# A change to a kernel

A Trainium2 kernel in Tile. Each change is traced through the code before it is run; then its result is given, and at the end why.

## The inputs

From the reference program:

~~~python
D_MODEL = 1024
BATCH = 1
SEQ = 512
DEPTH = 2
DEC_BATCH = 8
DEC_SEQ = 8
PAST_LEN = 4096
PAGE_SIZE = 128
D_RNN = D_MODEL
N_RNN_BLOCKS = 16
RNN_BLOCK = D_RNN // N_RNN_BLOCKS
CONV_A_WIDTH = 4
C_LRU = 8.0
D_SC = D_MODEL
CONV_B_WIDTH = 3
PROJ_COLS = D_RNN + 3 * D_SC + 2 * D_MODEL
N_KEYS = 128
N_EXPERTS = N_KEYS * N_KEYS
PEER_HEADS = 8
D_KEY = 256
D_KEY_HALF = D_KEY // 2
TOPK = 16
PEER_BLOCK = 128
EPS = 1e-6
kernel_name = "hybrid_rglru_shortconv_peer_step"
_drawn_inputs = setup_inputs
def setup_inputs(seed: int = 0) -> dict:
    key = jax.random.key(seed)
    ks = jax.random.split(key, 32)
    D = D_MODEL
    f32 = jnp.float32
    def nrm(k, shape, s):
        return jax.random.normal(k, shape, f32) * s
    a0 = jax.random.uniform(ks[18], (DEPTH, D_RNN), f32, 0.9, 0.999)
    a_base = a0 ** (1.0 / C_LRU)
    rg_lambda = jnp.log(a_base) - jnp.log1p(-a_base)
    return {
        'x_prompt': nrm(ks[0], (BATCH, SEQ, D), 1.0),
        'x_sample': nrm(ks[1], (DEC_BATCH, DEC_SEQ, D), 1.0),
        'c_prompt': nrm(ks[2], (BATCH, D), 1.0),
        'c_sample': nrm(ks[3], (DEC_BATCH, D), 1.0),
        'state_conv_a': nrm(ks[4], (DEPTH, DEC_BATCH, CONV_A_WIDTH - 1, D_RNN), 1.0),
        'state_h': nrm(ks[5], (DEPTH, DEC_BATCH, D_RNN), 0.5),
        'state_conv_b': nrm(ks[6], (DEPTH, DEC_BATCH, CONV_B_WIDTH - 1, D_SC), 1.0),
        'w_ada': nrm(ks[7], (DEPTH, D, 6 * D), 0.5 * D ** -0.5),
        'b_ada': nrm(ks[8], (DEPTH, 6 * D), 0.02),
        'norm1': 1.0 + nrm(ks[9], (DEPTH, D), 0.02),
        'norm2': 1.0 + nrm(ks[10], (DEPTH, D), 0.02),
        'w_in': nrm(ks[11], (DEPTH, D, PROJ_COLS), D ** -0.5),
        'conv_a_w': nrm(ks[12], (DEPTH, CONV_A_WIDTH, D_RNN), CONV_A_WIDTH ** -0.5),
        'conv_a_b': nrm(ks[13], (DEPTH, D_RNN), 0.02),
        'rg_w_a': nrm(ks[14], (DEPTH, N_RNN_BLOCKS, RNN_BLOCK, RNN_BLOCK), RNN_BLOCK ** -0.5),
        'rg_b_a': nrm(ks[15], (DEPTH, D_RNN), 0.02),
        'rg_w_x': nrm(ks[16], (DEPTH, N_RNN_BLOCKS, RNN_BLOCK, RNN_BLOCK), RNN_BLOCK ** -0.5),
        'rg_b_x': nrm(ks[17], (DEPTH, D_RNN), 0.02),
        'rg_lambda': rg_lambda,
        'conv_b_w': nrm(ks[19], (DEPTH, CONV_B_WIDTH, D_SC), CONV_B_WIDTH ** -0.5),
        'w_out': nrm(ks[20], (DEPTH, D, D), D ** -0.5),
        'peer_w_q': nrm(ks[21], (DEPTH, D, PEER_HEADS * D_KEY), D ** -0.5),
        'peer_sub_keys': nrm(ks[22], (DEPTH, PEER_HEADS, 2, N_KEYS, D_KEY_HALF), D_KEY_HALF ** -0.5),
        'peer_u': nrm(ks[23], (DEPTH, N_EXPERTS, D), D ** -0.5),
        'peer_v': nrm(ks[24], (DEPTH, N_EXPERTS, D), 0.5 * PEER_HEADS ** -0.5),
        'final_norm': 1.0 + nrm(ks[25], (D,), 0.02),
    }
def setup_inputs(seed=0):
    import zlib
    import numpy as np
    out = dict(_drawn_inputs(seed))
    spreads = {}
    factors = {'norm2': 5.873, 'rg_b_a': 8.0, 'rg_b_x': 6.534, 'final_norm': 2.788}
    for name, (base, spread) in spreads.items():
        noise = np.random.default_rng([zlib.crc32(name.encode()), seed]).standard_normal(out[name].shape)
        drawn = base * np.exp(spread * noise) if base else spread * noise
        out[name] = __import__('jax').numpy.asarray(drawn.astype(out[name].dtype))
    for name, factor in factors.items():
        out[name] = (out[name] * factor).astype(out[name].dtype)
    return out
~~~

## The kernel

This version passes the check below. Parts that the changes do not touch are left out, as marked.

~~~python
import collections
from contextlib import ExitStack
import numpy as np
import concourse.bass as bass
import concourse.tile as tile
from concourse import mybir
from concourse.masks import make_identity
from concourse._compat import with_exitstack
F32 = mybir.dt.float32
F32R = mybir.dt.float32r
BF16 = mybir.dt.bfloat16
F16 = mybir.dt.float16
I32 = mybir.dt.int32
U32 = mybir.dt.uint32
AF = mybir.ActivationFunctionType
ALU = mybir.AluOpType
AX = mybir.AxisListType
P = 128
L = 2
D = 1024
KT = D // P
NP = 512
SB, ST = 8, 8
NS = SB * ST
T = NP + NS
HA = 256
PARTS = [(0, HA), (HA, NP)]
NSEQ = 1 + SB
NEXP = 16384
TD = 384
NT = TD // P
NG = (NP - TD) // 64
NA = 64
NS_ = NA - 16
GI = 8
NCH = TD // 16
EPS = 1e-6
NEG = -3.0e38
GS = 16384.0
LEN = [16 // (a + 1) for a in range(16)]
OFF = [sum(LEN[:a]) for a in range(16)]
NC = sum(LEN)
ROWSETS = [(0, 1), (1, 2), (2, 3), (3, 4), (4, 5), (5, 8), (8, 16)]
AHEAD = 2000
NB = 4
NOW = 0
TROW = 1
PACE = 0.8
NAT = 18
ONPE = (0, 256)
SQ = 4
X1, X2, X3 = 2, 3, 5
EARLY = 20000
BOTH = 5
UAHEAD = 1
RAWS, HIS = 6, 4
ROWS = 5
XTS = 3
WORK = 9
SIDE = (2.5, 3.0)
MPUMP, QRATE, ARATE, BPUMP = 2.5, 0.0, 0.35, (2.9, 1.0)
O_BADA, O_N1, O_N2, O_CAB, O_RBA, O_RBX, O_LAM, O_CAW, O_CBW, NV = 0, 48, 56, 64, 72, 80, 88, 96, 128, 152
@with_exitstack
def hybrid_step(ctx: ExitStack, tc: tile.TileContext, xT, cT, wada, vecs, fnorm, win, wout, wq, swin, swout, swq, subk,
                rgwa, rgwx, bufa, h0, bufb, uT, utab, vtab, o_y, o_ca, o_h, o_cb):
    nc = tc.nc
    V, S, G, PE, SY = nc.vector, nc.scalar, nc.gpsimd, nc.tensor, nc.sync
    cp = ctx.enter_context(tc.tile_pool(name="cp", bufs=1))
    st = ctx.enter_context(tc.tile_pool(name="st", bufs=3))
    ps = ctx.enter_context(tc.tile_pool(name="ps", bufs=2, space=bass.MemoryType.PSUM))
    dr = ctx.enter_context(tc.tile_pool(name="dr", bufs=1, space=bass.MemoryType.DRAM))
    def bank(name):
        return ps.tile([P, 512], F32, tag="bank", bufs=4, name=name)
    def small(name):
        return ps.tile([P, 512], F32, tag="small", bufs=2, name=name)
    def ubank(name):
        return ps.tile([P, 512], F32, tag="u", bufs=2, name=name)
    x = cp.tile([P, KT, T], F32, name="x")
    ss = cp.tile([P, T], F32, name="ss")
    cs = st.tile([P, KT, NSEQ], F32, tag="rows", bufs=ROWS, name="cs")
    vall = cp.tile([P, L, NV], F32, name="vall")
    vts = [vall[:, l, :] for l in range(L)]
    with tc.high_priority(offset=EARLY):
        SY.dma_start(cs, cT)
        SY.dma_start(vall, vecs)
    ident = cp.tile([P, P], F32, name="ident")
    make_identity(nc, ident)
    eye2 = cp.tile([P, 64], F32, name="eye2")
    V.tensor_tensor(out=eye2, in0=ident[:, 0:64], in1=ident[:, 64:128], op=ALU.add)
    ones = cp.tile([P, P], F32, name="ones")
    G.memset(ones, 1.0 / D)
    eps = cp.tile([P, 1], F32, name="eps")
    G.memset(eps, EPS)
    iota2 = cp.tile([P, P, 2], F16, name="iota2")
    G.iota(iota2, pattern=[[1, P], [0, 2]], base=0, channel_multiplier=0, allow_small_or_imprecise_dtypes=True)
    io16 = cp.tile([P, 16], F16, name="io16")
    V.tensor_copy(io16, iota2[:, 0:16, 0])
    offs = cp.tile([P, 16], F16, name="offs")
    doff = cp.tile([P, 16], F16, name="doff")
    for a in range(16):
        G.memset(offs[:, a:a + 1], float(OFF[a]))
        G.memset(doff[:, a:a + 1], float(OFF[a] - OFF[a - 1]) if a else 0.0)
    c32 = cp.tile([P, KT, 32], F32, name="c32")
    G.memset(c32, 0.0)
    V.tensor_copy(c32[:, :, 0:NSEQ], cs)
    sel = cp.tile([P, NSEQ], F32, name="sel")
    V.tensor_tensor(out=sel, in0=ident[:, 0:NSEQ], in1=ident[:, 32:32 + NSEQ], op=ALU.add)
    for j in (64, 96):
        V.tensor_tensor(out=sel, in0=sel, in1=ident[:, j:j + NSEQ], op=ALU.add)
    def split_blk(raw, nm):
        hi = st.tile([P, D], F32R, tag="hi", bufs=HIS, name=f"hi_{nm}")
        lo = st.tile([P, D], F32R, tag="lo", bufs=HIS, name=f"lo_{nm}")
        with tc.high_priority(offset=AHEAD):
            S.activation(hi, raw, AF.Copy)
            anchor[0] = V.tensor_tensor(out=lo, in0=raw, in1=hi.bitcast(F32), op=ALU.subtract).ins
        return hi, lo
    def load_pair(src, nm, ahead=AHEAD):
        raw = [st.tile([P, D], F32, tag="raw", bufs=RAWS, name=f"raw{u}_{nm}") for u in range(2)]
        with tc.high_priority(offset=ahead):
            for u in range(2):
                SY.dma_start(raw[u], src[:, u, :])
        return raw
    def mm_tokens(out, hi, lo, xh, xl, parts=((0, NP),)):
        for c0, c1 in parts:
            for k in range(KT):
                w = slice(k * P, (k + 1) * P)
                for (a, b) in ((hi, xh), (hi, xl), (lo, xh)):
                    PE.matmul(out[:, c0:c1], a[:, w], b[:, k, c0:c1],
                              start=(k == 0 and a is hi and b is xh), stop=(k == KT - 1 and a is lo))
    gtasks = collections.deque()
    credit = [0.0]
    anchor = [None]
    def pump(n):
        credit[0] += n
        while credit[0] >= 1.0 and gtasks:
            with tc.issue_after(anchor[0]):
                gtasks.popleft()()
            credit[0] -= 1.0
        credit[0] = min(credit[0], 1.0)
    mods = {}
    late = []
    def ada(l, chunks, pool=None):
        if l not in mods:
            mods[l] = cp.tile([P, 48, NSEQ], F32, tag="mod", bufs=2, name=f"mod{l}")
        for ch in chunks:
            if pool and ch >= 3:
                both = pool.tile([P, 2, D], F32, tag="both", bufs=BOTH, name=f"both{l}_{ch}")
                with tc.high_priority(offset=EARLY):
                    SY.dma_start(both, wada[l, ch])
                raw = [both[:, 0, :], both[:, 1, :]]
            else:
                raw = load_pair(wada[l, ch], f"ada{l}_{ch}", EARLY if pool else AHEAD)
            pm = small(f"pm{l}_{ch}")
            for k in range(KT):
                j = k % 4
                PE.matmul(pm[j * 32:(j + 1) * 32, 0:256], c32[:, k, :], raw[k // 4][:, j * 256:(j + 1) * 256],
                          start=(k < 4), stop=(k >= 4))
            if pool:
                S.activation(first[:, ch * 256:(ch + 1) * 256], pm[:, 0:256], AF.Copy)
                continue
            ms = st.tile([P, 256], F32, tag="rows", bufs=ROWS, name=f"ms{l}_{ch}")
            S.activation(ms, pm[:, 0:256], AF.Copy)
            settle()
            late.append(lambda l=l, ch=ch, ms=ms: bring(l, ch, 1, ms))
    def bring(l, ch, n, ms):
        pt = small(f"pt{l}_{ch}")
        for q in range(2 * n):
            PE.matmul(pt[:, q * 16:q * 16 + NSEQ], ms[:, q * P:(q + 1) * P], sel, start=True, stop=True)
        V.tensor_tensor(out=mods[l][:, 2 * ch:2 * (ch + n), :],
                        in0=pt[:, 0:32 * n].rearrange("p (q s) -> p q s", s=16)[:, :, 0:NSEQ],
                        in1=vts[l][:, O_BADA + 2 * ch:O_BADA + 2 * (ch + n)].unsqueeze(2)
                        .to_broadcast([P, 2 * n, NSEQ]), op=ALU.add)
    def settle():
        while late:
            late.pop()()
    def squares(pool, tag, k, c0, c1, nm):
        if k == 0:
            S.activation(ss[:, c0:c1], x[:, k, c0:c1], AF.Square)
        else:
            sq = pool.tile([P, T], F32, tag=tag[0], bufs=tag[1], name=f"sq{nm}_{k}_{c0}")
            S.activation(sq[:, c0:c1], x[:, k, c0:c1], AF.Square)
            V.tensor_tensor(out=ss[:, c0:c1], in0=ss[:, c0:c1], in1=sq[:, c0:c1], op=ALU.add)
    def all_squares(c0, n, sq):
        S.activation(sq[:, :, 0:n], x[:, :, c0:c0 + n], AF.Square)
        if c0 not in ONPE:
            V.tensor_reduce(out=ss[:, c0:c0 + n], in_=sq[:, :, 0:n].rearrange("p k t -> p t k"), axis=AX.X, op=ALU.add)
            sq = None
        sums[c0] = (n, sq)
    sums = {}
    def rstd(c0, c1, nm):
        parts = sorted(s for s in sums if c0 <= s < c1)
        pv = (ubank if parts else small)(f"pv{nm}_{c0}")
        for s0 in parts:
            n, sq = sums.pop(s0)
            for k in range(KT if sq is not None else 1):
                PE.matmul(pv[:, s0 - c0:s0 - c0 + n], ones, sq[:, k, 0:n] if sq is not None else ss[:, s0:s0 + n],
                          start=(k == 0), stop=(sq is None or k == KT - 1))
        if not parts:
            PE.matmul(pv[:, 0:c1 - c0], ones, ss[:, c0:c1], start=True, stop=True)
        S.activation(ss[:, c0:c1], pv[:, 0:c1 - c0], AF.Sqrt, bias=eps[:, 0:1])
        V.reciprocal(ss[:, c0:c1], ss[:, c0:c1])
    def scales(pool, mod, nrm, part, nm):
        A = pool.tile([P, KT, NSEQ], F32, tag="A", bufs=1, name=f"A{nm}")
        V.scalar_tensor_tensor(out=A, in0=mod[:, (part + 1) * KT:(part + 2) * KT, :], scalar=1.0,
                               in1=nrm.unsqueeze(2).to_broadcast([P, KT, NSEQ]), op0=ALU.add, op1=ALU.mult)
        return A, mod[:, part * KT:(part + 1) * KT, :]
    def norm_mod(A, B, nm, put, ready=False):
        for c0, c1 in PARTS:
            if c0 == HA:
                settle()
            if not ready:
                rstd(c0, c1, nm)
            for k in range(KT):
                tmp = st.tile([P, NP], F32, tag="rows", bufs=ROWS, name=f"nt{nm}_{k}_{c0}")
                V.scalar_tensor_tensor(out=tmp[:, c0:c1], in0=x[:, k, c0:c1], scalar=A[:, k, 0:1], in1=ss[:, c0:c1],
                                       op0=ALU.mult, op1=ALU.mult)
                put(k, tmp, c0, c1, B[:, k, 0:1])
    def per_seq(v):
        return v.unsqueeze(3).to_broadcast([P, KT, SB, ST])
    def norm_samples(out, A, B):
        out4 = by_step(out)
        V.tensor_tensor(out=out, in0=x[:, :, NP:T], in1=ss[:, NP:T].unsqueeze(1).to_broadcast([P, KT, NS]), op=ALU.mult)
        V.tensor_tensor(out=out4, in0=out4, in1=per_seq(A[:, :, 1:NSEQ]), op=ALU.mult)
        V.tensor_tensor(out=out4, in0=out4, in1=per_seq(B[:, :, 1:NSEQ]), op=ALU.add)
    def by_step(v):
        return v.rearrange("p k (b t) -> p k b t", b=SB)
    def split_shift(hi, lo, tmp, shift):
        S.activation(hi, tmp, AF.Identity, bias=shift)
        V.scalar_tensor_tensor(out=lo, in0=tmp, scalar=shift, in1=hi.bitcast(F32), op0=ALU.add, op1=ALU.subtract)
    def split_whole(hi, lo, src):
        S.activation(hi, src, AF.Copy)
        V.tensor_tensor(out=lo, in0=src, in1=hi.bitcast(F32), op=ALU.subtract)
    def decay_rates():
        lam = vall[:, :, O_LAM:O_LAM + KT]
        cc, cn, chf, e, z, z2 = (cp.tile([P, L, KT], F32, name=n) for n in ("cc", "cn", "chf", "e", "z", "z2"))
# ... lines 236 to 251 left out
    def mixer(l, vt, mod):
        with tc.tile_pool(name=f"hn{l}", bufs=1) as hn, tc.tile_pool(name=f"mg{l}", bufs=1) as mg:
            hnh, hnl = (hn.tile([P, KT, NP], F32R, tag=n, bufs=1, name=f"{n}{l}") for n in ("hnh", "hnl"))
            mgf = mg.tile([P, KT, NP], F32, name="mgf")
            with tc.tile_pool(name=f"mx{l}", bufs=1) as mx:
                mixer_in(l, vt, mod, mx, hnh, hnl, mgf)
            mgh, mgl = (hn.tile([P, KT, NP], F32R, tag=t, bufs=1, name=f"{n}{l}")
# ... lines 259 to 262 left out
            for pr in range(KT // 2):
                raw = load_pair(wout[l, pr], f"wo{l}_{pr}")
                ks = (2 * pr, 2 * pr + 1)
                hl = [split_blk(raw[u], f"wo{l}_{ks[u]}") for u in range(2)]
                for c0, c1 in PARTS if pr == KT // 2 - 1 else ((0, NP),):
                    for u, k in enumerate(ks):
                        po = bank(f"po{l}_{k}_{c0}")
                        mm_tokens(po, *hl[u], mgh, mgl, ((c0, c1),))
# ... lines 271 to 273 left out
    def mixer_in(l, vt, mod, mx, hnh, hnl, mgf):
        rgs = [[mx.tile([P, P], F32, name=f"rg{l}_{n}_{m}") for m in range(2)] for n in range(4)]
        ba = mx.tile([P, KT, SB, 3], F32, name="ba")
        hz = mx.tile([P, KT, SB], F32, name="hz")
        bb = mx.tile([P, KT, SB, 2], F32, name="bb")
        ca_o = mx.tile([P, KT, NSEQ, 3], F32, name="ca_o")
        h_o = mx.tile([P, KT, NSEQ], F32, name="h_o")
        cb_o = mx.tile([P, KT, NSEQ, 2], F32, name="cb_o")
        xp = mx.tile([P, NP + 3], F32, name="xp")
        up = mx.tile([P, NP + 2], F32, name="up")
        cn, chf = (d[:, l, :] for d in decay)
        A, B = scales(mx, mod, vt[:, O_N1:O_N1 + KT], 0, f"a{l}")
# ... lines 286 to 296 left out
        def work(nm, shape=(NP,)):
            return mx.tile([P, *shape], F32, tag="w", bufs=WORK, name=f"{nm}{l}")
        def load_rg(c, pair):
            for t_, d_ in zip(pair, (rgwa, rgwx)):
                for h in range(2):
                    SY.dma_start(t_[h * 64:(h + 1) * 64, h * 64:(h + 1) * 64], d_[l, h][:, c, :])
        chain = samples(l, vt, mod, mx, A, B, work, load_rg, rgs[2:], (ba, hz, bb), (ca_o, h_o, cb_o))
        steps = [0.0]
        def beside():
            if todo:
                n = todo.pop(0)
                ada(n // 24, [n % 24])
            steps[0] += SIDE[l]
            while steps[0] >= 1.0:
                steps[0] -= 1.0
                if next(chain, None) is None:
                    steps[0] = -1e9
            if steps[0] < -1.0:
                pump(MPUMP)
        todo = list(range(8, 48 - NB)) if l == 0 else []
        for c in range(KT):
            blks = []
            rga, rgx = rgs[c % 2]
            load_rg(c, rgs[c % 2])
            def proj(g):
                if g % 2 == 0:
                    raw = load_pair(win[l, 3 * c + g // 2], f"wi{l}_{c}_{g}")
                    blks.extend([raw[0], raw[1]])
                hi, lo = split_blk(blks[g], f"wi{l}_{c}_{g}")
                o = bank(f"pj{l}_{c}_{g}")
                mm_tokens(o, hi, lo, hnh, hnl, PARTS if c == 0 and g < 2 else ((0, NP),))
                beside()
                return o
            def v(off, n=1):
                return vt[:, off + c * n:off + (c + 1) * n]
            pa = proj(0)
            S.activation(xp[:, 3:3 + NP], pa, AF.Copy)
            S.activation(ca_o[:, c, 0, :], xp[:, NP:NP + 3], AF.Copy)
            xc = work(f"xc{c}_")
# ... lines 336 to 345 left out
            for (o, w, b) in ((r, rga, O_RBA), (gi, rgx, O_RBX)):
                pg = (small if o is r else ubank)(f"pg{l}_{c}_{b}")
                PE.matmul(pg, w, xc, start=True, stop=True)
                S.activation(o, pg, AF.Sigmoid, bias=v(b))
            pgb = proj(2)
            sgb = work(f"sgb{c}_")
# ... lines 352 to 364 left out
            V.tensor_tensor(out=sga, in0=sga, in1=h, op=ALU.mult)
            pc = proj(3)
            cg = work(f"cg{c}_")
            S.activation(cg, pc, AF.Copy)
            pxs = proj(4)
            V.tensor_tensor(out=up[:, 2:2 + NP], in0=cg, in1=pxs, op=ALU.mult)
# ... lines 371 to 381 left out
        for _ in chain:
            pass
        settle()
        SY.dma_start(o_ca[l], ca_o)
        SY.dma_start(o_h[l], h_o)
        SY.dma_start(o_cb[l], cb_o)
    def samples(l, vt, mod, mx, A1, B1, work, load_rg, rgs, state, new):
# ... lines 389 to 392 left out
        def product(src, lhs, nm, put):
# ... lines 394 to 402 left out
            tm = st.tile([P, 512], F32, tag="rows", bufs=ROWS, name=f"tm{l}_{nm}")
# ... lines 404 to 409 left out
        def halves(v):
            return v.rearrange("p (r q) t -> p r q t", r=2)
        def given(pt):
            return pt.rearrange("p (q r t) -> p r q t", q=4, r=2)
        def evict(out, func):
            return lambda pt: S.activation(halves(out), given(pt), func)
        def over(v):
            return v.unsqueeze(2).to_broadcast([P, KT, NS])
        def taps(out, src, off, n):
            out4 = by_step(out)
            w = vt[:, off:off + KT * n].rearrange("p (k w) -> p k w", w=n)
            tmp = work(f"tap{off}_", grid)
            for j in range(n):
                o = out4 if j == 0 else by_step(tmp)
                V.tensor_tensor(out=o, in0=src[:, :, :, j:j + ST],
                                in1=w[:, :, j:j + 1].unsqueeze(3).to_broadcast([P, KT, SB, ST]), op=ALU.mult)
                if j:
                    V.tensor_tensor(out=out, in0=out, in1=tmp, op=ALU.add)
# ... lines 428 to 432 left out
        xs = mx.tile([P, KT, SB, ST + 3], F32, tag="sx", bufs=1, name=f"xs{l}")
        V.tensor_copy(xs[:, :, :, 0:3], ba)
        def put_xa(pt):
            for r in range(2):
                S.activation(xs[:, 4 * r:4 * r + 4, :, 3:3 + ST],
                             given(pt)[:, r].rearrange("p q (b t) -> p q b t", b=SB), AF.Copy)
# ... lines 439 to 450 left out
        for o, pg, b in ((r, pgs[0], O_RBA), (gi, pgs[1], O_RBX)):
# ... lines 452 to 457 left out
        S.activation(r, r, AF.Tanh, scale=-0.5)
# ... lines 459 to 462 left out
        ah = mx.tile([P, KT, SB], F32, name="ah")
# ... lines 464 to 477 left out
        us = mx.tile([P, KT, SB, ST + 2], F32, tag="sx", bufs=1, name=f"us{l}")
        V.tensor_copy(us[:, :, :, 0:2], bb)
        cg = work("scg", grid)
        yield from product(swin[l, 3], hs, "cg", evict(cg, AF.Copy))
        def put_u(pt):
            for r_ in range(2):
                q = slice(4 * r_, 4 * r_ + 4)
                V.tensor_tensor(out=us[:, q, :, 2:2 + ST], in0=by_step(cg)[:, q],
                                in1=given(pt)[:, r_].rearrange("p q (b t) -> p q b t", b=SB), op=ALU.mult)
# ... lines 487 to 505 left out
        xt = st.tile([P, D], F32, tag="xt", bufs=XTS, name=f"xts{l}")
        token_rows(xt, h2, f"s{l}")
        sv, si = mx.tile([P, 8, 16], F32, name="svs"), mx.tile([P, 8, 16], U32, name="sis")
        for j in range(2):
            qt = work(f"sqt{j}_")
            yield from product(swq[l, j], h2, f"wq{j}", lambda pt: S.activation(qt, pt, AF.Copy))
            sk = st.tile([P, 4, 2, P], F32, tag="rows", bufs=ROWS, name=f"sks{l}_{j}")
# ... lines 513 to 525 left out
        gidx, gate, dot = (cp.tile([P, 1, 4, 16], t, tag=n, bufs=1, name=f"{n}{l}")
                           for n, t in (("gidxs", I32), ("gates", F32), ("dots", F32)))
        ii, jj = (mx.tile([P, 4, 16], F32, name=n) for n in ("iis", "jjs"))
        flat = "p h k -> p (h k)"
        combine(mx, sv.rearrange("p (h a) k -> p h a k", a=2), si.rearrange("p (h a) k -> p h a k", a=2), 4, f"s{l}",
                gate[:, 0], ii.rearrange(flat), jj.rearrange(flat), lambda us_: None, wide_pool=st)
        V.scalar_tensor_tensor(out=jj, in0=ii, scalar=float(P), in1=jj, op0=ALU.mult, op1=ALU.add)
        V.tensor_scalar(out=gidx[:, 0], in0=jj, scalar1=float(l * NEXP), scalar2=None, op0=ALU.add)
        work_of = Gathered(f"s{l}", gidx, gate, dot, {0: xt})
        work_of.first(0, range(4))
        work_of.second(1, lambda g, acc: finish_samples(l, mod, acc))
        yield 1
    def finish_samples(l, mod, acc):
        pf = small(f"pfs{l}")
        for k in range(KT):
            PE.matmul(pf[:, k * 64:(k + 1) * 64], acc[:, k * P:(k + 1) * P], eye2, start=True, stop=True)
        tmp = st.tile([P, KT, SB, ST], F32, tag="rows", bufs=ROWS, name=f"fin{l}")
        V.tensor_tensor(out=tmp, in0=pf.rearrange("p (k b t) -> p k b t", k=KT, b=SB),
                        in1=per_seq(mod[:, 5 * KT:6 * KT, 1:NSEQ]), op=ALU.mult)
        V.tensor_tensor(out=x[:, :, NP:T], in0=x[:, :, NP:T], in1=tmp.rearrange("p k b t -> p k (b t)"), op=ALU.add)
        all_squares(NP, NS, st.tile([P, KT, P], F32, tag="rows", bufs=ROWS, name=f"sqs{l}"))
    def token_rows(xt, src, nm):
        for q in range(2):
            pt = small(f"pxt{nm}_{q}")
            for kk in range(4):
                k = 4 * q + kk
                for h in (0, 64):
                    PE.matmul(pt[h:h + 64, kk * P:(kk + 1) * P], src[:, k, :], ident, start=True, stop=True)
            S.activation(xt[:, q * 512:(q + 1) * 512], pt, AF.Copy)
    class Gathered:
        def __init__(self, nm, gidx, gate, dot, xt):
            self.nm, self.gidx, self.gate, self.dot, self.xt, self.acc = nm, gidx, gate, dot, xt, {}
        def rows_of(self, tab, nm, g, h, k):
            rt = st.tile([P, D], F32, tag="rows", bufs=ROWS, name=f"{nm}{self.nm}_{g}_{h}_{k}")
            G.indirect_dma_start(out=rt, out_offset=None, in_=tab,
                                 in_offset=bass.IndirectOffsetOnAxis(ap=self.gidx[:, g, h, k:k + 1], axis=0))
            return rt
        def udot(self, g, h, k):
            ur = self.rows_of(utab, "ur", g, h, k)
            V.tensor_tensor_reduce(out=ur, in0=ur, in1=self.xt[g], scale=1.0, scalar=0.0, op0=ALU.mult, op1=ALU.add,
                                   accum_out=self.dot[:, g, h, k:k + 1])
        def weigh(self):
            flat = "p g h k -> p (g h k)"
            S.activation(self.dot, self.dot, AF.Gelu)
            V.tensor_tensor(out=self.dot.rearrange(flat), in0=self.dot.rearrange(flat), in1=self.gate.rearrange(flat),
                            op=ALU.mult)
        def vsum(self, g, h, k):
            vr = self.rows_of(vtab, "vr", g, h, k)
            w = self.dot[:, g, h, k:k + 1]
            if h == 0 and k == 0:
                self.acc[g] = st.tile([P, D], F32, tag="xt", bufs=XTS, name=f"acc{self.nm}_{g}")
                V.tensor_scalar(out=self.acc[g], in0=vr, scalar1=w, scalar2=None, op0=ALU.mult)
            else:
                V.scalar_tensor_tensor(out=self.acc[g], in0=vr, scalar=w, in1=self.acc[g], op0=ALU.mult, op1=ALU.add)
        def first(self, g, heads):
            gtasks.extend([lambda h=h, k=k: self.udot(g, h, k) for h in heads for k in range(16)])
        def second(self, n, finish):
            gtasks.append(self.weigh)
            for g in range(n):
                gtasks.extend([lambda g=g, h=h, k=k: self.vsum(g, h, k) for h in range(4) for k in range(16)])
                gtasks.append(lambda g=g: finish(g, self.acc[g]))
    def peer(l, vt, mod):
        g2 = mod[:, 5 * KT:6 * KT, :]
        gd = [dr.tile([P, P, 16], F32, name=f"gd{l}_{n}") for n in range(NCH)]
        ad = [dr.tile([P, 2, TD], F32, name=f"ad{l}_{n}") for n in range(NS_ // 2)]
        with tc.tile_pool(name=f"pg{l}", bufs=1) as pg:
            h2h = pg.tile([P, NT + 1, KT, P], F32R, name="h2h")
            h2l = pg.tile([P, NT + 1, KT, P], F32R, name="h2l")
            gidx, gate, dot = (cp.tile([P, NG, 4, 16], t, tag=n, bufs=1, name=f"{n}{l}")
                               for n, t in (("gidx", I32), ("gate", F32), ("dot", F32)))
            work_of = Gathered(f"p{l}", gidx, gate, dot, {})
            def u_mm(i, hi, lo):
                pu = (ubank if i < NA else small)(f"pu{l}_{i}")
                for k in range(KT):
                    w = slice(k * P, (k + 1) * P)
                    for (a, b) in ((hi, h2h), (hi, h2l), (lo, h2h)):
                        PE.matmul(pu[:, 0:TD], a[:, w], b[:, 0:NT, k, :],
                                  start=(k == 0 and a is hi and b is h2h), stop=(k == KT - 1 and a is lo))
                return pu
            def finish(g, acc):
                pf = small(f"pf{l}_{g}")
                for k in range(KT):
                    PE.matmul(pf[:, k * 64:(k + 1) * 64], acc[:, k * P:(k + 1) * P], eye2, start=True, stop=True)
                c0 = TD + 64 * g
                for k in range(KT):
                    V.scalar_tensor_tensor(out=x[:, k, c0:c0 + 64], in0=pf[:, k * 64:(k + 1) * 64],
                                           scalar=g2[:, k, 0:1], in1=x[:, k, c0:c0 + 64], op0=ALU.mult, op1=ALU.add)
            sl = [pg.tile([P, 4, P], F16, name=f"sl{l}_{t}") for t in range(NT)]
            with tc.tile_pool(name=f"pa{l}", bufs=1) as pa:
                svd = [pa.tile([P, 16, 16], F32, name=f"svd{t}") for t in range(NT)]
                sid = [pa.tile([P, 16, 16], U32, name=f"sid{t}") for t in range(NT)]
                with tc.tile_pool(name=f"pq{l}", bufs=1) as pq:
                    queries(l, vt, mod, pq, h2h, h2l, svd, sid, work_of)
                work_of.second(NG, finish)
                with tc.tile_pool(name=f"pk{l}", bufs=1) as pk:
                    dense_slots(l, pk, svd, sid, sl)
            with tc.tile_pool(name=f"pc{l}", bufs=1) as pc:
                with tc.tile_pool(name=f"pr{l}", bufs=1) as pr:
                    res = phase_a(l, pg, pc, pr, sl, gd, ad, u_mm)
                with tc.tile_pool(name=f"pb{l}", bufs=1) as pb:
                    phase_b(l, pg, pc, pb, g2, gd, ad, res, u_mm, h2h, h2l)
    def topk_half(pool, sv, si, sc, nm, tick):
        V.max(out=sv[:, 0:8], in_=sc)
        V.max_index(out=si[:, 0:8], in_max=sv[:, 0:8], in_values=sc)
        s2 = pool.tile([P, P], F32, tag="s2", bufs=2, name=f"s2{nm}")
        V.match_replace(out=s2, in_to_replace=sv[:, 0:8], in_values=sc, imm_value=NEG)
        V.max(out=sv[:, 8:16], in_=s2)
        V.max_index(out=si[:, 8:16], in_max=sv[:, 8:16], in_values=s2)
        tick(1.0)
    def combine(pool, sv4, si4, nh, nm, gate, ii, jj, tick, gscale=None, bufs=1, wide_pool=None):
        n = nh * 16
        cand = pool.tile([P, nh, NC], F32, tag="cand", bufs=bufs, name=f"cand{nm}")
# ... lines 638 to 643 left out
        fv = pool.tile([P, nh, 16], F32, tag="fv", bufs=bufs, name=f"fv{nm}")
        fi = pool.tile([P, nh, 16], U32, tag="fi", bufs=bufs, name=f"fi{nm}")
        for h in range(nh):
            V.max(out=fv[:, h, 0:8], in_=cand[:, h, :])
            V.max_index(out=fi[:, h, 0:8], in_max=fv[:, h, 0:8], in_values=cand[:, h, :])
            c2 = pool.tile([P, NC], F32, tag="c2", bufs=2, name=f"c2{nm}_{h}")
# ... lines 650 to 653 left out
        ex = pool.tile([P, nh, 16], F32, tag="ex", bufs=bufs, name=f"ex{nm}")
        sm = pool.tile([P, nh], F32, tag="sm", bufs=bufs, name=f"sm{nm}")
        V.tensor_tensor(out=ex, in0=fv, in1=fv[:, :, 0:1].to_broadcast([P, nh, 16]), op=ALU.subtract)
        S.activation(ex, ex, AF.Exp)
        sif = pool.tile([P, nh, 2, 16], F16, tag="sif", bufs=bufs, name=f"sif{nm}")
        V.tensor_copy(sif, si4)
        dsi = pool.tile([P, nh, 16], F16, tag="dsi", bufs=bufs, name=f"dsi{nm}")
        V.tensor_copy(dsi[:, :, 0:1], sif[:, :, 0, 0:1])
        V.tensor_tensor(out=dsi[:, :, 1:16], in0=sif[:, :, 0, 1:16], in1=sif[:, :, 0, 0:15], op=ALU.subtract)
        pf = pool.tile([P, n], F16, tag="pf", bufs=bufs, name=f"pf{nm}")
        V.tensor_copy(pf, fi.rearrange("p h k -> p (h k)"))
        if wide_pool is None:
            eqpr = pool.tile([P, 2, n, 16], F16, tag="wide", bufs=bufs, name=f"eq{nm}")
        else:
            eqpr = wide_pool.tile([P, 2, n, 16], F16, tag="rows", bufs=ROWS, name=f"eq{nm}")
        eq, pr = eqpr[:, 0], eqpr[:, 1]
        t8 = pool.tile([P, n, 8], F16, tag="half", bufs=bufs, name=f"t8{nm}")
        bo = pool.tile([P, n], F16, tag="bo", bufs=bufs, name=f"bo{nm}")
        def rows(out):
            V.tensor_tensor(out=t8, in0=pr[:, :, 0:8], in1=pr[:, :, 8:16], op=ALU.add)
            V.tensor_tensor(out=t8[:, :, 0:4], in0=t8[:, :, 0:4], in1=t8[:, :, 4:8], op=ALU.add)
            V.tensor_tensor(out=t8[:, :, 0:2], in0=t8[:, :, 0:2], in1=t8[:, :, 2:4], op=ALU.add)
            V.tensor_tensor(out=out.unsqueeze(2), in0=t8[:, :, 0:1], in1=t8[:, :, 1:2], op=ALU.add)
            tick(0.2 * nh)
# ... lines 678 to 686 left out
        V.tensor_tensor(out=pr4, in0=eq4, in1=dsi.unsqueeze(2).to_broadcast(heads), op=ALU.mult)
        rows(ii)
        V.tensor_tensor(out=eq, in0=bo.unsqueeze(2).to_broadcast(wide), in1=io16.unsqueeze(1).to_broadcast(wide),
                        op=ALU.is_equal)
        V.tensor_tensor(out=pr4, in0=eq4, in1=sif[:, :, 1, :].unsqueeze(2).to_broadcast(heads), op=ALU.mult)
        tick(0.4 * nh)
        rows(jj)
        V.tensor_reduce(out=sm, in_=ex, axis=AX.X, op=ALU.add)
        V.reciprocal(sm, sm)
        if gscale is not None:
            V.tensor_scalar(out=sm, in0=sm, scalar1=gscale, scalar2=None, op0=ALU.mult)
        V.tensor_tensor(out=gate, in0=ex, in1=sm.unsqueeze(2).to_broadcast([P, nh, 16]), op=ALU.mult)
    def queries(l, vt, mod, pq, h2h, h2l, svd, sid, work_of):
        keep = pq.tile([P, KT, NP - TD], F32, name="keep")
        svg = pq.tile([P, NG, 8, 16], F32, name="svg")
        sig = pq.tile([P, NG, 8, 16], U32, name="sig")
        def tick(us):
            pump(QRATE * us)
        def put(k, tmp, c0, c1, shift):
            ts, src = slice(c0 // P, c1 // P), tmp[:, c0:c1].rearrange("p (a t) -> p a t", t=P)
            split_shift(h2h[:, ts, k, :], h2l[:, ts, k, :], src, shift)
            if c1 > TD:
                S.activation(keep[:, k, :], tmp[:, TD:NP], AF.Identity, bias=shift)
        norm_mod(*scales(pq, mod, vt[:, O_N2:O_N2 + KT], 3, f"b{l}"), f"b{l}", put)
        if l == 0:
            ada(1, range(24 - NB, 24))
            settle()
        for m in range(8):
            raw = load_pair(wq[l, m], f"wq{l}_{m}")
            sk = pq.tile([P, 2, P], F32, tag="sk", bufs=2, name=f"sk{l}_{m}")
            SY.dma_start(sk, subk[l, m])
            sg = pq.tile([P, NG * P], F32, tag="sg", bufs=2, name=f"sg{l}_{m}")
            sd = pq.tile([P, 2, TD], F32, tag="sd", bufs=2, name=f"sd{l}_{m}")
            qts = []
            for u in range(2):
                hp = m + 8 * u
                hi, lo = split_blk(raw[u], f"wq{l}_{hp}")
                pqs = bank(f"pq{l}_{hp}")
                for t0, t1 in ((0, 2), (2, 4)) if m == 0 else ((0, 4),):
                    for k in range(KT):
                        w = slice(k * P, (k + 1) * P)
                        for (a, b) in ((hi, h2h), (hi, h2l), (lo, h2h)):
                            PE.matmul(pqs[:, t0 * P:t1 * P], a[:, w], b[:, t0:t1, k, :],
                                      start=(k == 0 and a is hi and b is h2h), stop=(k == KT - 1 and a is lo))
                qt = pq.tile([P, NP], F32, tag="qt", bufs=2, name=f"qt{l}_{hp}")
                S.activation(qt, pqs, AF.Copy)
                qts.append(qt)
                if u:
                    pgs = small(f"pgs{l}_{m}")
                    for g in range(NG):
                        for w in range(2):
                            PE.matmul(pgs[w * 64:(w + 1) * 64, g * P:(g + 1) * P],
                                      qts[w][:, TD + 64 * g:TD + 64 * g + 64], sk[:, w, :], start=True, stop=True)
                    S.activation(sg, pgs[:, 0:NG * P], AF.Copy)
                pd = small(f"pd{l}_{hp}")
                for t in range(NT):
                    PE.matmul(pd[:, t * P:(t + 1) * P], qt[:, t * P:(t + 1) * P], sk[:, u, :], start=True, stop=True)
                S.activation(sd[:, u, :], pd[:, 0:TD], AF.Copy)
            for g in range(NG):
                topk_half(pq, svg[:, g, m, :], sig[:, g, m, :], sg[:, g * P:(g + 1) * P], f"g{l}_{m}_{g}", tick)
            if m == TROW:
                for g in range(NG):
                    work_of.xt[g] = st.tile([P, D], F32, tag="xt", bufs=XTS, name=f"xt{l}_{g}")
                    token_rows(work_of.xt[g], keep[:, :, g * 64:(g + 1) * 64], f"{l}_{g}")
            if m % 2:
                h = m // 2
                ii = pq.tile([P, NG, 16], F32, tag="ii", bufs=1, name=f"iig{l}_{h}")
                jj = pq.tile([P, NG, 16], F32, tag="jj", bufs=1, name=f"jjg{l}_{h}")
                combine(pq, svg[:, :, m - 1:m + 1, :], sig[:, :, m - 1:m + 1, :], NG, f"g{l}_{h}",
                        work_of.gate[:, :, h, :], ii.rearrange("p g k -> p (g k)"), jj.rearrange("p g k -> p (g k)"),
                        tick)
                V.scalar_tensor_tensor(out=jj, in0=ii, scalar=float(P), in1=jj, op0=ALU.mult, op1=ALU.add)
                V.tensor_scalar(out=work_of.gidx[:, :, h, :], in0=jj, scalar1=float(l * NEXP), scalar2=None, op0=ALU.add)
                for g in range(NG):
                    work_of.first(g, (h,))
            for u in range(2):
                for t in range(NT):
                    topk_half(pq, svd[t][:, m + 8 * u, :], sid[t][:, m + 8 * u, :], sd[:, u, t * P:(t + 1) * P],
                              f"d{l}_{m}_{u}_{t}", tick)
    def dense_slots(l, pk, svd, sid, sl):
        for t in range(NT):
            ii, jj, gg, gl = (pk.tile([P, P], F32, tag=n, bufs=2, name=f"{n}d{l}_{t}") for n in ("ii", "jj", "gg", "gl"))
            gh = pk.tile([P, P], F16, tag="gh", bufs=2, name=f"ghd{l}_{t}")
            combine(pk, svd[t].rearrange("p (h a) k -> p h a k", a=2), sid[t].rearrange("p (h a) k -> p h a k", a=2),
                    8, f"d{l}_{t}", gg.rearrange("p (h k) -> p h k", h=8), ii, jj, lambda us: pump(ARATE * us),
                    gscale=GS, bufs=2)
            V.tensor_copy(gh, gg)
            V.tensor_tensor(out=gl, in0=gg, in1=gh, op=ALU.subtract)
            V.tensor_tensor(out=gg, in0=gg, in1=gl, op=ALU.subtract)
            pt = small(f"ptd{l}_{t}")
            for n, s_ in enumerate((ii, jj, gg, gl)):
                PE.transpose(pt[:, n * P:(n + 1) * P], s_, ident)
            S.activation(sl[t].rearrange("p a b -> p (a b)"), pt, AF.Copy)
    def phase_a(l, pg, pc, pa, sl, gd, ad, u_mm):
        def tick(us):
            pump(ARATE * us)
        def slot(t, a, c0):
            return sl[t][:, a, c0:c0 + 4].rearrange("p (g n) -> p g n", n=2).unsqueeze(2).to_broadcast([P, 2, P, 2])
        def gate_piece(t, ch):
            n = t * 8 + ch
            pool, tag = (pc, "at") if n % 2 and n < NAT else (pa, "stg")
            stg = pool.tile([P, P, 16], F32, tag=tag, bufs=2, name=f"stg{l}_{t}_{ch}")
            for q in range(4):
                c0 = ch * 16 + q * 4
                oh = []
                for a in range(2):
                    o = pa.tile([P, 2, P, 2], F16, tag=f"oh{a}", bufs=1 + a, name=f"oh{a}{l}_{t}_{c0}")
# ... lines 794 to 796 left out
                A = pa.tile([P, 2, 2, P, 2], F16, tag="A", bufs=2, name=f"A{l}_{t}_{c0}")
# ... lines 798 to 801 left out
                for n in range(4):
                    for z in range(2):
                        PE.matmul(pgm[:, n * P:(n + 1) * P], oh[1][:, n // 2, :, n % 2], A[:, z, n // 2, :, n % 2],
                                  start=(z == 0), stop=(z == 1))
                S.activation(stg[:, :, 4 * q:4 * q + 4].rearrange("p i t -> p t i"),
                             pgm.rearrange("p (t i) -> p t i", i=P), AF.Copy, scale=1.0 / GS)
            S.dma_start(gd[t * 8 + ch], stg)
        tasks = []
        for t in range(NT):
            tasks += [(9.0, lambda t=t, ch=ch: gate_piece(t, ch)) for ch in range(8)]
        total = sum(c for c, _ in tasks)
        ti, done = 0, 0.0
        res = {}
        for pr in range(NA // 2):
            raw = load_pair(uT[l, pr], f"u{l}_{pr}")
            i0 = 2 * pr // GI * GI
            if 2 * pr < NS_:
                ao = pg.tile([P, 2, TD], F32, tag="ao", bufs=2, name=f"ao{l}_{pr}")
            else:
                if i0 not in res:
                    res[i0] = pc.tile([P, GI, TD], F32, tag="at", bufs=2, name=f"at{l}_{i0}")
                ao = res[i0][:, 2 * pr - i0:2 * pr - i0 + 2, :]
            for u in range(2):
                i = 2 * pr + u
                hi, lo = split_blk(raw[u], f"u{l}_{i}")
                pu = u_mm(i, hi, lo)
                S.activation(ao[:, u, :], pu[:, 0:TD], AF.Gelu)
            if 2 * pr < NS_:
                S.dma_start(ad[pr], ao)
            while ti < len(tasks) and done <= total * (pr + 1) / (NA // 2 * PACE):
                done += tasks[ti][0]
                with tc.high_priority(offset=NOW):
                    tasks[ti][1]()
                ti += 1
        while ti < len(tasks):
            with tc.high_priority(offset=NOW):
                tasks[ti][1]()
            ti += 1
        return res
    def phase_b(l, pg, pc, pb, g2, gd, ad, res, u_mm, h2h, h2l):
        pv = []
        for t in range(NT):
            pv.append([(bank if t < 2 else ubank)(f"pvo{l}_{t}_{q}") for q in range(2)])
        wht, wlt = (h_[:, NT, :, :].rearrange("p k t -> p (k t)") for h_ in (h2h, h2l))
        order = list(range(NA, P, GI)) + list(range(NS_, NA, GI)) + list(range(0, NS_, GI))
        def meet(pair):
            i0, pr = pair
            uraw = load_pair(uT[l, i0 // 2 + pr], f"ub{l}_{i0}_{pr}")
            ao = pg.tile([P, 2, TD], F32, tag="ao", bufs=2, name=f"ao{l}_{i0 + 2 * pr}")
            for u in range(2):
                i = i0 + 2 * pr + u
                hi, lo = split_blk(uraw[u], f"ub{l}_{i}")
                pu = u_mm(i, hi, lo)
                S.activation(ao[:, u, :], pu[:, 0:TD], AF.Gelu)
            return ao
        def products(t, n, wh, wl, vh, vl):
            tk = slice(t * P, (t + 1) * P)
            for (a, b) in ((wh, vh), (wh, vl), (wl, vh)):
                for q in range(2):
                    PE.matmul(pv[t][q], a[:, tk], b[:, q * 512:(q + 1) * 512],
                              start=(n == 0 and a is wh and b is vh), stop=(n == P - 1 and a is wl))
        pairs = [(i0, pr) for i0 in order for pr in range(GI // 2)]
        acts = {}
        gt = at = None
        for n, (i0, pr) in enumerate(pairs):
            for p_ in pairs[n:n + 1 + UAHEAD]:
                if p_[0] >= NA and p_ not in acts:
                    acts[p_] = meet(p_)
            if n == P // 2 - SQ:
                S.activation(pb.tile([P, 1], F32, name="spare"), eps, AF.Sqrt)
            if pr == 0:
                gt = pb.tile([P, NCH, GI, 16], F32, tag="gt", bufs=2, name=f"gt{l}_{i0}")
                for c in range(NCH):
                    SY.dma_start(gt[:, c], gd[c][:, i0:i0 + GI, :])
                at = res.get(i0)
                if i0 < NS_:
                    at = pc.tile([P, GI, TD], F32, tag="at", bufs=2, name=f"at{l}_{i0}")
                    for c in range(GI // 2):
                        SY.dma_start(at[:, 2 * c:2 * c + 2, :], ad[i0 // 2 + c])
            vraw = load_pair(vtab[l * NEXP + (i0 + 2 * pr) * P:l * NEXP + (i0 + 2 * pr + 2) * P, :]
                             .rearrange("(a j) d -> j a d", a=2), f"v{l}_{i0}_{pr}")
            for u in range(2):
                i = i0 + 2 * pr + u
                w = acts[(i0, pr)][:, u, :] if at is None else at[:, i - i0, :]
                vh, vl = split_blk(vraw[u], f"v{l}_{i}")
                wh, wl = (w_[:, u * TD:(u + 1) * TD] for w_ in (wht, wlt))
                V.tensor_tensor(out=w.rearrange("p (n t) -> p n t", t=16), in0=w.rearrange("p (n t) -> p n t", t=16),
                                in1=gt[:, :, i - i0, :], op=ALU.mult)
                S.activation(wh, w, AF.Copy)
                V.tensor_tensor(out=wl, in0=w, in1=wh.bitcast(F32), op=ALU.subtract)
                for t in range(NT):
                    products(t, 2 * n + u, wh, wl, vh, vl)
                pump(BPUMP[i0 < NA])
        for _ in range(1000):
            pump(1)
        ys, sq = (pb.tile([P, NT, KT, P], F32, tag="gt", bufs=2, name=f"{n_}{l}") for n_ in ("ys", "sq"))
        all_squares(TD, P, sq[:, 1])
        for t in range(NT):
            yt = ys[:, t].rearrange("p k t -> p (k t)")
            for q in range(2):
                S.activation(yt[:, q * 512:(q + 1) * 512], pv[t][q], AF.Copy)
            cols = slice(t * P, (t + 1) * P)
            for q in range(2):
                pt = small(f"pyt{l}_{t}_{q}")
                for kk in range(4):
                    k = 4 * q + kk
# ... lines 908 to 914 left out
    for l in range(L):
        vt = vts[l]
        if l == 0:
            with tc.tile_pool(name="ia", bufs=1) as ia:
                first = ia.tile([P, D * 2], F32, name="first")
# ... lines 920 to 934 left out
    with tc.tile_pool(name="fp", bufs=1) as fp:
        fn = fp.tile([P, KT], F32, name="fn")
        SY.dma_start(fn, fnorm)
        y = fp.tile([P, KT, T], F32, name="y")
# ... lines 939 to 945 left out
def _chan(a):
    a = np.moveaxis(a, -1, 0)
    a = a.reshape((KT, P) + a.shape[1:])
    return np.swapaxes(a, 0, 1)
# ... lines 950 to 957 left out
    def pm(v, lead=()):
        return v.reshape(L, -1, P).transpose(0, 2, 1)
# ... lines 960 to 978 left out
    def state(a):
        return f(np.stack([_chan(a[l]) for l in range(L)], 0))
# ... lines 981 to 986 left out
_OUTS = [(P, KT, T), (L, P, KT, NSEQ, 3), (L, P, KT, NSEQ), (L, P, KT, NSEQ, 2)]
def kernel(**inputs):
# ... lines 989 to 992 left out
    for name, a in _layout(inputs).items():
        arrays[f"in_{name}_dram"] = a
        args.append(nc.dram_tensor(f"in_{name}_dram", a.shape, mybir.dt.from_np(a.dtype), kind="ExternalInput").ap())
    for n, shape in enumerate(_OUTS):
        args.append(nc.dram_tensor(f"out_{n}_dram", shape, F32, kind="ExternalOutput").ap())
# ... lines 998 to 1009 left out
~~~

## The check

Each version is built for the chip and then run in the instruction-level simulator with its race detector on. The run must end, and the outputs must be finite and agree with the reference within bounds. A version can fail by a data race, a semaphore race, a deadlock, NaN or inf, wrong values, a read of memory that it has not written, or a refusal by the build. The simulator fills memory that was never written with NaN and refuses most reads of bytes that still belong to an earlier tile. Tile gives a tile its slot at its first write; tiles of one tag take their slots in the order in which the code first writes them, while other ready work may be reordered; a deadlock over slots is found when the kernel is built.

## Change 1, to the kernel above

~~~diff
--- before.py
+++ after.py
@@ -30,7 +30,7 @@
 TD = 384
 NT = TD // P
 NG = (NP - TD) // 64
-NA = 64
+NA = 72
 NS_ = NA - 16
 GI = 8
 NCH = TD // 16
@@ -42,9 +42,9 @@
 NC = sum(LEN)
 ROWSETS = [(0, 1), (1, 2), (2, 3), (3, 4), (4, 5), (5, 8), (8, 16)]
 AHEAD = 2000
-NB = 4
 NOW = 0
 TROW = 1
+TIES = (14, 18, 22)
 PACE = 0.8
 NAT = 18
 ONPE = (0, 256)
@@ -57,8 +57,8 @@
 ROWS = 5
 XTS = 3
 WORK = 9
-SIDE = (2.5, 3.0)
-MPUMP, QRATE, ARATE, BPUMP = 2.5, 0.0, 0.35, (2.9, 1.0)
+SIDE = (3.0, 3.5)
+MPUMP, QRATE, ARATE, BPUMP = 2.5, 0.0, 0.3, (3.0, 1.0)
 O_BADA, O_N1, O_N2, O_CAB, O_RBA, O_RBX, O_LAM, O_CAW, O_CBW, NV = 0, 48, 56, 64, 72, 80, 88, 96, 128, 152
 @with_exitstack
 def hybrid_step(ctx: ExitStack, tc: tile.TileContext, xT, cT, wada, vecs, fnorm, win, wout, wq, swin, swout, swq, subk,
@@ -304,8 +304,7 @@
         steps = [0.0]
         def beside():
             if todo:
-                n = todo.pop(0)
-                ada(n // 24, [n % 24])
+                ada(l, [todo.pop(0)])
             steps[0] += SIDE[l]
             while steps[0] >= 1.0:
                 steps[0] -= 1.0
@@ -313,7 +312,7 @@
                     steps[0] = -1e9
             if steps[0] < -1.0:
                 pump(MPUMP)
-        todo = list(range(8, 48 - NB)) if l == 0 else []
+        todo = list(range(8, 24)) if l == 0 else []
         for c in range(KT):
             blks = []
             rga, rgx = rgs[c % 2]
@@ -594,14 +593,27 @@
             gidx, gate, dot = (cp.tile([P, NG, 4, 16], t, tag=n, bufs=1, name=f"{n}{l}")
                                for n, t in (("gidx", I32), ("gate", F32), ("dot", F32)))
             work_of = Gathered(f"p{l}", gidx, gate, dot, {})
+            ends = {}
             def u_mm(i, hi, lo):
                 pu = (ubank if i < NA else small)(f"pu{l}_{i}")
                 for k in range(KT):
                     w = slice(k * P, (k + 1) * P)
                     for (a, b) in ((hi, h2h), (hi, h2l), (lo, h2h)):
-                        PE.matmul(pu[:, 0:TD], a[:, w], b[:, 0:NT, k, :],
-                                  start=(k == 0 and a is hi and b is h2h), stop=(k == KT - 1 and a is lo))
+                        ends[i] = PE.matmul(pu[:, 0:TD], a[:, w], b[:, 0:NT, k, :],
+                                            start=(k == 0 and a is hi and b is h2h),
+                                            stop=(k == KT - 1 and a is lo)).ins
                 return pu
+            def activations(pr, ao):
+                raw = load_pair(uT[l, pr], f"u{l}_{pr}")
+                for u in range(2):
+                    i = 2 * pr + u
+                    hi, lo = split_blk(raw[u], f"u{l}_{i}")
+                    pu = u_mm(i, hi, lo)
+                    S.activation(ao[:, u, :], pu[:, 0:TD], AF.Gelu)
+            def spilled(pr):
+                ao = pg.tile([P, 2, TD], F32, tag="ao", bufs=2, name=f"ao{l}_{pr}")
+                activations(pr, ao)
+                S.dma_start(ad[pr], ao)
             def finish(g, acc):
                 pf = small(f"pf{l}_{g}")
                 for k in range(KT):
@@ -618,10 +630,12 @@
                     queries(l, vt, mod, pq, h2h, h2l, svd, sid, work_of)
                 work_of.second(NG, finish)
                 with tc.tile_pool(name=f"pk{l}", bufs=1) as pk:
-                    dense_slots(l, pk, svd, sid, sl)
+                    for pr in range(TIES[-1] // 2 + 1):
+                        spilled(pr)
+                    dense_slots(l, pk, svd, sid, sl, ends)
             with tc.tile_pool(name=f"pc{l}", bufs=1) as pc:
                 with tc.tile_pool(name=f"pr{l}", bufs=1) as pr:
-                    res = phase_a(l, pg, pc, pr, sl, gd, ad, u_mm)
+                    res = phase_a(l, pg, pc, pr, sl, gd, activations, spilled)
                 with tc.tile_pool(name=f"pb{l}", bufs=1) as pb:
                     phase_b(l, pg, pc, pb, g2, gd, ad, res, u_mm, h2h, h2l)
     def topk_half(pool, sv, si, sc, nm, tick):
@@ -708,9 +722,7 @@
             if c1 > TD:
                 S.activation(keep[:, k, :], tmp[:, TD:NP], AF.Identity, bias=shift)
         norm_mod(*scales(pq, mod, vt[:, O_N2:O_N2 + KT], 3, f"b{l}"), f"b{l}", put)
-        if l == 0:
-            ada(1, range(24 - NB, 24))
-            settle()
+        settle()
         for m in range(8):
             raw = load_pair(wq[l, m], f"wq{l}_{m}")
             sk = pq.tile([P, 2, P], F32, tag="sk", bufs=2, name=f"sk{l}_{m}")
@@ -763,7 +775,7 @@
                 for t in range(NT):
                     topk_half(pq, svd[t][:, m + 8 * u, :], sid[t][:, m + 8 * u, :], sd[:, u, t * P:(t + 1) * P],
                               f"d{l}_{m}_{u}_{t}", tick)
-    def dense_slots(l, pk, svd, sid, sl):
+    def dense_slots(l, pk, svd, sid, sl, ends):
         for t in range(NT):
             ii, jj, gg, gl = (pk.tile([P, P], F32, tag=n, bufs=2, name=f"{n}d{l}_{t}") for n in ("ii", "jj", "gg", "gl"))
             gh = pk.tile([P, P], F16, tag="gh", bufs=2, name=f"ghd{l}_{t}")
@@ -774,10 +786,11 @@
             V.tensor_tensor(out=gl, in0=gg, in1=gh, op=ALU.subtract)
             V.tensor_tensor(out=gg, in0=gg, in1=gl, op=ALU.subtract)
             pt = small(f"ptd{l}_{t}")
-            for n, s_ in enumerate((ii, jj, gg, gl)):
-                PE.transpose(pt[:, n * P:(n + 1) * P], s_, ident)
+            with tc.issue_after(ends[TIES[t]]):
+                for n, s_ in enumerate((ii, jj, gg, gl)):
+                    PE.transpose(pt[:, n * P:(n + 1) * P], s_, ident)
             S.activation(sl[t].rearrange("p a b -> p (a b)"), pt, AF.Copy)
-    def phase_a(l, pg, pc, pa, sl, gd, ad, u_mm):
+    def phase_a(l, pg, pc, pa, sl, gd, activations, spilled):
         def tick(us):
             pump(ARATE * us)
         def slot(t, a, c0):
@@ -812,22 +825,18 @@
         total = sum(c for c, _ in tasks)
         ti, done = 0, 0.0
         res = {}
-        for pr in range(NA // 2):
-            raw = load_pair(uT[l, pr], f"u{l}_{pr}")
+        p0 = TIES[-1] // 2 + 1
+        for pr in range(p0, NA // 2):
             i0 = 2 * pr // GI * GI
             if 2 * pr < NS_:
-                ao = pg.tile([P, 2, TD], F32, tag="ao", bufs=2, name=f"ao{l}_{pr}")
+                spilled(pr)
             else:
                 if i0 not in res:
                     res[i0] = pc.tile([P, GI, TD], F32, tag="at", bufs=2, name=f"at{l}_{i0}")
-                ao = res[i0][:, 2 * pr - i0:2 * pr - i0 + 2, :]
-            for u in range(2):
-                i = 2 * pr + u
-                hi, lo = split_blk(raw[u], f"u{l}_{i}")
-                pu = u_mm(i, hi, lo)
-                S.activation(ao[:, u, :], pu[:, 0:TD], AF.Gelu)
-            if 2 * pr < NS_:
-                S.dma_start(ad[pr], ao)
+                activations(pr, res[i0][:, 2 * pr - i0:2 * pr - i0 + 2, :])
+            if l + 1 < L:
+                with tc.high_priority(offset=AHEAD):
+                    ada(l + 1, range(24 * (pr - p0) // (NA // 2 - p0), 24 * (pr - p0 + 1) // (NA // 2 - p0)))
             while ti < len(tasks) and done <= total * (pr + 1) / (NA // 2 * PACE):
                 done += tasks[ti][0]
                 with tc.high_priority(offset=NOW):
@@ -837,6 +846,7 @@
             with tc.high_priority(offset=NOW):
                 tasks[ti][1]()
             ti += 1
+        settle()
         return res
     def phase_b(l, pg, pc, pb, g2, gd, ad, res, u_mm, h2h, h2l):
         pv = []
~~~

### Trace

1. The hunks in order.
- Constants: `NA` 64→72, so `NS_` 48→56. `NB` goes and `TIES = (14, 18, 22)` comes. `SIDE` is (3.0, 3.5), `ARATE` 0.3, `BPUMP` (3.0, 1.0).
- `beside`/`todo`: layer 0 chunks 8..23 only. Touches tags `raw`, `small`, `rows` and tile `mod`.
- `peer`: dict `ends`, helpers `activations` and `spilled`, with tags `ao`, `u`, `hi`, `lo` and DRAM `ad`. Pairs 0..11 are traced before `dense_slots`.
- `queries`: the layer 1 `ada` call is removed and `settle()` kept.
- `dense_slots`: the transposes sit under `tc.issue_after(ends[TIES[t]])`.
- `phase_a`: new signature, loop from `p0`, `ada(l + 1, ...)` inside it, and a final `settle()`.

2. Names. `spilled` and `activations` close over `ad`, `pg`, `u_mm` and `l`, all bound in `peer` before the first call. The call `phase_a(l, pg, pc, pr, sl, gd, activations, spilled)` matches the signature. No printed line still reads `NB`. `.ins` on a builder result is already used for `anchor[0]`. `split_blk` still sets that anchor.

3. Sizes from `NA`. `ad` has `NS_ // 2` = 28 tiles and `spilled(pr)` runs for pr 0..11 and 12..27, so each is written once. `res` gets i0 = 56 (pr 28..31) and i0 = 64 (pr 32..35). In `phase_b`, `order` is 72..120 (7 groups), 56, 64 (2), 0..48 (7): 16 groups, 64 pairs, 128 blocks. `meet` covers i ≥ 72. The `i0 < NS_` loads read `ad[i0 // 2 + c]`, at most ad[27]. `start` at n = 0 and `stop` at n = 127 stand.

4. Can tag `at` (2 slots) deadlock? `gate_piece` takes it for odd n below 18, and both `res` tiles live into `phase_b`. The limit is 216·(pr+1)/28.8 = 7.5·(pr+1), each task costing 9. At pr = 12 the limit is 97.5, so 11 tasks run. The task n = 17 needs 153 ≤ 7.5·(pr+1), met at pr = 20. At pr = 27 the limit 210 lets all 24 be issued. Every borrowed `at` tile is therefore traced before `res[56]` at pr = 28. In `phase_b`, the tile for i0 = 0 follows the last multiplication of group 56. No cycle.

5. PSUM. `u_mm` uses `ubank` for i < 72, and every such call lies before `pvo` takes both `u` slots. Calls in `meet` have i ≥ 72 and use `small`. Nothing asks for `u` during `phase_b`.

6. The early spills. `spilled(0..11)` reads `h2h[:, 0:NT]`, written by `put` in `queries`. `ends` then holds 0..23, so `ends[14]`, `ends[18]` and `ends[22]` exist. Can the PE edge close a cycle? Matmuls 0..22 need `raw`, `hi`/`lo`, `u` slots and `ao` slots. These are freed by splits, matmuls, Gelu and `S.dma_start(ad[pr], ao)`, none of which reads `sl` or a transpose result. The edge points backward in code. It carries no data: the `ii`..`gl` dependency on V remains a tracked one.

7. Pumps inside `dense_slots` are now anchored to the `lo` of block 23. The gathers hold `rows` slots until V passes it. Does that `lo` need a `rows` slot? It needs `raw[1]` and `hi`, and its `hi` slot needs matmul 19. None uses `rows`. Closed.

8. Space. `ao` (2 × 3072 B) coexists with `pa` and `pk`. The printed parts of `pk` come to about 34 KiB plus 6 KiB for `svd`/`sid`, against 24 KiB for `at` plus 24 KiB for `gt` later, with `pg` the same. Not the peak.

9. Layer 1 modulation. p0 = 12 and NA//2 − p0 = 24, so the range is `range(pr-12, pr-11)`: pr 12 gives chunk 0, pr 20 chunk 8, pr 35 chunk 23. All 24 are covered. `bring` of chunk ch runs at the next `ada`, and the last in `phase_a`'s closing `settle()`, before layer 1's mixer. For l = 1 the condition `l + 1 < L` is false. Tag `mod` has two slots for two layers.

10. Slots for these calls. Two `ms` tiles at most are live in `rows` (5) between one `ada` and the next. A `pm` is released by its copy to `ms`, then `pt` takes a `small` slot. Gathers between them release their slots through V work already traced. Priority does not reverse any of these dependencies.

11. Layer 0 modulation. `todo` has 16 entries, consumed by the first 16 `beside` calls. Chunk 23's `bring` used to run when chunk 24 arrived; now it stays in `late`. Who reads mods 46..47 before `settle()`? Only `finish_samples`, part 5, as a queued task behind 64 `udot`, `weigh` and 64 `vsum`: the 130th. Printed `proj` indices, with three pairs of blocks, allow at most 48 calls. Once the chain ends, pumps of 2.5 issue at most 120 tasks even over all 48, so it comes after `mixer_in`'s `settle()`. Closed by that line.

12. Does the faster chain read parts 2..4 too soon? Chunks 8..11 are brought by call 5 and 12..19 by call 13. At 3.0 steps a call, the chain has made 36 steps by call 12, formerly 30. The yields of `product` and the reads in `samples` are left out, so the step number of the second norm cannot be formed. This stays a small open risk.

13. The chain and main loop share `w` (9 slots), so interleaving matters. Rate 3.0 is layer 1's rate in the passing kernel, with the same `proj` calls, so layer 0's interleaving is one already built. Rate 3.5 is new for layer 1, and the long-lived tiles of `samples` are partly left out. The printed lines show no cycle.

14. Tag `xt` (3 slots): `xts`, `xt0`, `xt1` and each `acc`. Each `acc` follows, in the deque, the `udot` tasks that free `xts` or `xt`. The 1000 closing pumps empty the deque. The altered rates only move tasks.

15. Operands. Transposes are F32 in and out with `ident`. The `ada` matmuls have the form already used, writing four 32-partition groups of one bank with `start` only for k < 4, each to its own quadrant. As the Trainium skill's PSUM page states, the bits clear per bank and quadrant, so the groups do not erase each other.

16. Weighing. No fault is established. The riskiest new access is layer 1's `mod`, whose last chunk is closed by `settle()` before `return res`. What remains is the unseen pace of `samples`: an early modulation read or a `w` slot cycle. The forecast is a pass.

Verdict before the run: it passes the check (chance of passing: 80 in 100).

### Result

The version passed the check. It also gave the right result on a Trainium2 chip.

## Why change 1 passed

A near version read memory that it had not written, or went out of bounds:

~~~text
RuntimeError: Attempt to read data for sbuf tensor mod1_7793 (id: 1177) accessed memory that's uninitialized
~~~

From that version to this one:

~~~diff
--- before.py
+++ after.py
@@ -826,5 +826,6 @@
         ti, done = 0, 0.0
         res = {}
-        for pr in range(TIES[-1] // 2 + 1, NA // 2):
+        p0 = TIES[-1] // 2 + 1
+        for pr in range(p0, NA // 2):
             i0 = 2 * pr // GI * GI
             if 2 * pr < NS_:
@@ -834,7 +835,7 @@
                     res[i0] = pc.tile([P, GI, TD], F32, tag="at", bufs=2, name=f"at{l}_{i0}")
                 activations(pr, res[i0][:, 2 * pr - i0:2 * pr - i0 + 2, :])
-            if l + 1 < L and pr % 3:
+            if l + 1 < L:
                 with tc.high_priority(offset=AHEAD):
-                    ada(l + 1, range(pr - pr // 3 - 1, min(pr - pr // 3, 24)))
+                    ada(l + 1, range(24 * (pr - p0) // (NA // 2 - p0), 24 * (pr - p0 + 1) // (NA // 2 - p0)))
             while ti < len(tasks) and done <= total * (pr + 1) / (NA // 2 * PACE):
                 done += tasks[ti][0]
~~~

Layer 1's modulation table could most easily have broken. Its chunks used to come from `todo = list(range(8, 48 - NB))` (layer 1 chunks 0 to 19) and `ada(1, range(24 - NB, 24))` (20 to 23). Both sources are gone, so only the call in `phase_a` fills `mods[1]`.

With `p0` = 12 and `NA // 2` = 36 that call passes `range(pr - 12, pr - 11)`. The pairs 12 to 35 give chunks 0 to 23, one each. Each `bring` runs at the next `ada`, and the last at `settle()` before `return res`, ahead of layer 1's mixer.

The near version kept a formula that skips multiples of 3 and would give chunk 0 at pr = 1, but its loop also began at 12. Pair 13 gave chunk 8, pair 14 chunk 9, pair 16 chunk 10, pair 35 chunk 23. Chunks 0 to 7, columns 0 to 15 of `mod1`, were never written. These are parts 0 and 1, which `scales(mx, mod, vt[:, O_N1:O_N1 + KT], 0, ...)` takes for layer 1's first norm. The message names `mod1_7793` as uninitialized; the reading instruction is not named, but that norm is the likely first reader.

The deciding rule comes from the code and the message: every column needs a write before its read.

The trace in hindsight. The forecast was right. Step 9 decided it: it ran the new range at pr 12, 20 and 35, got chunks 0, 8 and 23, and closed the last one with the final `settle()`. Recounting confirms step 4 (11 tasks at pr = 12, n = 17 at pr = 20, all 24 by pr = 27), step 3 (16 groups, 64 pairs) and step 11 (130th task against at most 120). Steps 12 and 13 left doubts resting on unprinted lines of `samples`, and step 11 counts `proj` calls partly from left-out lines. The pass settles both: the build found no `w` slot cycle, and the simulator found no early modulation read.

To carry over. When the calls that fill a table are moved into a loop with a different start, run the index formula from the loop's real first trip to its last, and check that every column is written and the final deferred write is flushed before the first reader.
